# A change to a kernel

A Trainium2 kernel in Tile for eight cores. Each change is traced through the code before it is run; then its result is given, and at the end why.

## The inputs

From the reference program:

~~~python
D_MODEL = 1024
BATCH = 1
SEQ = 512
DEPTH = 1
EPS = 1e-6
SSM_EXPAND = 2
D_INNER = SSM_EXPAND * D_MODEL
SSM_HEAD_DIM = 64
N_SSM_HEADS = D_INNER // SSM_HEAD_DIM
N_SSM_GROUPS = 4
D_STATE = 128
SSM_CONV = 4
SSM_CHUNK = 128
CONV_DIM = D_INNER + 2 * N_SSM_GROUPS * D_STATE
D_SC = D_MODEL
SC_CONV = 3
N_ATT_HEADS = 16
ATT_HEAD_DIM = 64
ATT_V_DIM = 64
Q_LORA = 384
KV_LORA = 256
N_IDX_HEADS = 8
D_IDX = 64
TOPK_MAX = 256
Q_BLOCK = 128
ATT_SCALE = ATT_HEAD_DIM ** -0.5
IDX_SCALE = (N_IDX_HEADS * D_IDX) ** -0.5
N_EXPERT_GROUPS = 4
EXPERTS_PER_GROUP = 4
N_EXPERTS = N_EXPERT_GROUPS * EXPERTS_PER_GROUP
D_EXPERT = 512
TOP_K_EXPERTS = 2
SPLIT_SIZES = (D_INNER, CONV_DIM, N_SSM_HEADS,
               D_SC, D_SC, D_SC,
               Q_LORA, KV_LORA, D_IDX, N_IDX_HEADS,
               D_MODEL, D_MODEL, D_MODEL)
SPLIT_POINTS = tuple(int(v) for v in np.cumsum(SPLIT_SIZES)[:-1])
N_IN = int(sum(SPLIT_SIZES))
F32 = jnp.float32
~~~

The reference program's inputs, by name, type and shape, before any split over the cores:

~~~text
x: bfloat16 [1, 512, 1024]
norm1_g: bfloat16 [1, 1024]
w_in: bfloat16 [1, 1024, 12008]
ssm_conv_w: bfloat16 [1, 4, 3072]
ssm_conv_b: bfloat16 [1, 3072]
ssm_dt_bias: bfloat16 [1, 32]
ssm_a_log: bfloat16 [1, 32]
ssm_d: bfloat16 [1, 32]
ssm_norm_g: bfloat16 [1, 2048]
ssm_w_out: bfloat16 [1, 2048, 1024]
sc_conv_w: bfloat16 [1, 3, 1024]
sc_w_out: bfloat16 [1, 1024, 1024]
att_q_norm_g: bfloat16 [1, 384]
att_kv_norm_g: bfloat16 [1, 256]
idx_k_norm_g: bfloat16 [1, 64]
att_w_uq: bfloat16 [1, 384, 16, 64]
idx_w_q: bfloat16 [1, 384, 8, 64]
att_w_uk: bfloat16 [1, 16, 64, 256]
att_w_uv: bfloat16 [1, 16, 256, 64]
att_w_out: bfloat16 [1, 1024, 1024]
mix_w_out: bfloat16 [1, 1024, 1024]
norm2_g: bfloat16 [1, 1024]
moe_w_group: bfloat16 [1, 1024, 4]
moe_b_group: bfloat16 [1, 4]
moe_w_expert: bfloat16 [1, 1024, 16]
moe_b_expert: bfloat16 [1, 16]
moe_w_gate: bfloat16 [1, 16, 1024, 512]
moe_w_up: bfloat16 [1, 16, 1024, 512]
moe_w_down: bfloat16 [1, 16, 512, 1024]
final_norm_g: bfloat16 [1024]
~~~

## The kernel

This version passes the check below. Parts that the changes do not touch are left out, as marked.

~~~python
from concourse import mybir
import concourse.bass as bass
from concourse.masks import make_identity
AF = mybir.ActivationFunctionType
ALU = mybir.AluOpType
AX = mybir.AxisListType
bf = mybir.dt.bfloat16
f16 = mybir.dt.float16
f32 = mybir.dt.float32
G = [list(range(8))]
ALL = ("core_a", "core_b", "hbm")
EPS = 1e-6
DBG = None
def input_shard_spec():
    return {
        "sc_conv_w": (None, None, ALL),
        "ssm_d": (None, ALL),
        "moe_w_gate": (None, ALL, None, None),
        "moe_w_up": (None, ALL, None, None),
        "moe_w_down": (None, ALL, None, None),
    }
def kernel(tc, ins, outs):
# ... lines 23 to 25 left out
    V, S, P, T, D = nc.vector, nc.scalar, nc.gpsimd, nc.tensor, nc.sync
    W = ins["w_in"]
    def dbg(name, ap):
        if DBG is None:
            return
        t = nc.dram_tensor(name, list(ap.shape), ap.dtype)
        DBG[name] = 1
        D.dma_start(out=t[tuple(slice(None) for _ in ap.shape)], in_=ap)
    def exchange(dst, src, **kw):
        with tc.collective(replica_groups=G, shared_outs=[dst], sems=1) as cc:
            (recv,) = cc.sems
            inc = cc.remote_dma_broadcast_einops(dst, src, remote_sem=recv, **kw)
            cc.wait_inc(recv, inc, acquire=[dst])
    with tc.sbuf_pool(name="ov", bufs=1) as ov, tc.sbuf_pool(name="sb", bufs=1) as pool, \
            tc.sbuf_pool(name="wk", bufs=2) as wk, tc.psum_pool(name="ps", bufs=4) as pp, tc.manual_schedule(engines={mybir.EngineType.SP, mybir.EngineType.Pool}):
        def psum(tag, dt=f32, n=512):
            return pp.tile([128, n], dt, name="ps_" + tag, tag=tag, bufs=dict(p=3, l=2, t=2, o=1)[tag])
        def psa(dt=f32, n=512, tag="p"):
            return psum(tag, dt, n)
        def psb(dt=f32, n=512):
            return psum("l", dt, n)
        def sb(shape, dt, name, tag=None):
            if isinstance(tag, int):
                return ov.tile(shape, dt, name=name, offset=tag)
            return pool.tile(shape, dt, name=name, tag=tag or name)
        def tmpf(shape=(128, 512), dt=f32):
            return wk.tile(list(shape), dt, name="tmpf", tag="tmpf", bufs=6)
        def urgent():
            g = tc.high_priority()
            g.__enter__()
            return lambda: g.__exit__(None, None, None)
        def after(dma, ins):
            tc.add_manual_dep(dma.ins, ins.ins.name, mybir.DependencyInfo(
                mybir.DependencyClass.Sync, mybir.DependencyReason.DATA), reason="bulk load behind an exchange")
# ... lines 60 to 62 left out
        S.dma_start(out=g1[:], in_=ins["norm1_g"][0:1, :].to_broadcast([64, 1024]))
# ... lines 64 to 68 left out
        hi, lo = slice(64, 128), slice(0, 64)
        def wcols(t, at, off, n, step):
            return D.dma_start(out=t[:, :, at:at + n],
                        in_=W[0, :, bass.ds(step + off, n)].rearrange("(k p) n -> p k n", p=128))
# ... lines 73 to 89 left out
        P.dma_start(out=prm[8:12, :], in_=cw[0, :, bass.ds((pid // 2) * 128 + 2048, 128)])
        P.dma_start(out=prm[12:16, :], in_=cw[0, :, bass.ds((pid // 2) * 128 + 2560, 128)])
# ... lines 92 to 99 left out
        def rstd(dst, ss, inv, n, np_=slice(0, 128)):
            V.tensor_scalar(out=dst, in0=ss, scalar1=inv, scalar2=EPS, op0=ALU.mult, op1=ALU.add)
            P.tensor_tensor(out=dst, in0=dst, in1=mhalf[np_].to_broadcast([np_.stop - np_.start, n]), op=ALU.pow)
# ... lines 103 to 116 left out
        def send(n, dst, src, **kw):
            inc = cc.remote_dma_broadcast_einops(dst, src, remote_sem=cc.sems[n], **kw)
            cc.wait_inc(cc.sems[n], inc, acquire=[dst])
# ... lines 120 to 128 left out
        for hl in range(2):
# ... lines 130 to 134 left out
        P.dma_start(out=prm[16:18, :], in_=cb[0, bass.ds(pid * 256, 256)].rearrange("(j p) -> j p", p=128))
        P.dma_start(out=prm[18:19, :], in_=cb[0:1, bass.ds((pid // 2) * 128 + 2048, 128)])
        P.dma_start(out=prm[19:20, :], in_=cb[0:1, bass.ds((pid // 2) * 128 + 2560, 128)])
        P.dma_start(out=prm[20:23, :], in_=ins["sc_conv_w"][0])
        P.dma_start(out=prm[23:39, :], in_=ins["ssm_norm_g"][0].rearrange("(j p) -> j p", p=128))
# ... lines 140 to 146 left out
        for hl in range(2):
# ... lines 148 to 162 left out
        P.affine_select(out=cmask[64:128, :], in_=cmask[64:128, :], compare_op=ALU.is_ge, fill=-1e30, base=192,
                        pattern=[[-1, 704]], channel_multiplier=1)
        P.affine_select(out=cmask[0:64, :], in_=cmask[0:64, :], compare_op=ALU.is_ge, fill=-1e30, base=448,
                        pattern=[[-1, 704]], channel_multiplier=1)
        tri = sb([128, 128], f32, "tri")
        P.affine_select(out=tri[:], in_=ones32[:], compare_op=ALU.is_ge, fill=0.0, base=0,
                        pattern=[[1, 128]], channel_multiplier=-1)
        P.iota(iota[:], pattern=[[1, 128]], base=-1024, channel_multiplier=0, allow_small_or_imprecise_dtypes=True)
        dtx = sb([128, 3, 32], f32, "dtx")
        V.tensor_tensor(out=dtx[hi, 0], in0=pl[hi, 328:360], in1=gkv[hi, 320:352], op=ALU.add)
        V.tensor_scalar(out=dtx[hi, 1], in0=dtx[hi, 0], scalar1=-1.0, scalar2=None, op0=ALU.mult)
        V.tensor_tensor(out=dtx[hi, 1], in0=dtx[hi, 1], in1=dtx[hi, 0], op=ALU.min)
        widx = sb([128, 8], f32, "widx")
        V.tensor_scalar(out=widx[hi], in0=pl[hi, 320:328], scalar1=512.0 ** -0.5, scalar2=None, op0=ALU.mult)
        V.tensor_scalar(out=widx[lo], in0=pl[lo, 384:392], scalar1=512.0 ** -0.5, scalar2=None, op0=ALU.mult)
# ... lines 178 to 180 left out
        V.scalar_tensor_tensor(out=knf[hi], in0=pl[hi, 256:320], scalar=rsl[hi, 0:1], in1=gkv[hi, 256:320],
                               op0=ALU.mult, op1=ALU.mult)
        kst = sb([128, 2, 2, 64], f16, "kst")
        V.tensor_copy(kst[hi, 0], knf[hi].unsqueeze(1).to_broadcast([64, 2, 64]))
        V.tensor_tensor(out=kst[hi, 1], in0=knf[hi].unsqueeze(1).to_broadcast([64, 2, 64]), in1=kst[hi, 0], op=ALU.subtract)
        kvf = tmpf([128, 256])
        V.scalar_tensor_tensor(out=kvf[hi], in0=pl[hi, 0:256], scalar=rsl[hi, 1:2], in1=gkv[hi, 0:256],
                               op0=ALU.mult, op1=ALU.mult)
        kvs = tmpf([128, 2, 256], f16)
        V.tensor_copy(kvs[hi, 0, :], kvf[hi])
        V.tensor_tensor(out=kvs[hi, 1, :], in0=kvf[hi], in1=kvs[hi, 0, :], op=ALU.subtract)
# ... lines 192 to 194 left out
        for hl in range(2):
# ... lines 196 to 203 left out
        V.scalar_tensor_tensor(out=cqf[:], in0=pl[lo, 0:384], scalar=rsl[lo, 2:3], in1=gq[:], op0=ALU.mult, op1=ALU.mult)
        cqs = tmpf([64, 2, 384], f16)
        V.tensor_copy(cqs[:, 0, :], cqf[:])
        V.tensor_tensor(out=cqs[:, 1, :], in0=cqf[:], in1=cqs[:, 0, :], op=ALU.subtract)
        pt = psum("t", f16, 384)
        for hl in range(2):
# ... lines 210 to 214 left out
        S.activation(dtx[hi, 1], dtx[hi, 1], AF.Ln, bias=ones32[hi, 0:1])
        dd = sb([128, 2, 32], f32, "dd")
        V.scalar_tensor_tensor(out=dd[hi, 0], in0=dtx[hi, 0], scalar=0.0, in1=dtx[hi, 1], op0=ALU.max, op1=ALU.add)
        V.scalar_tensor_tensor(out=dd[hi, 1], in0=dd[hi, 0], scalar=-1.0, in1=dtx[hi, 2], op0=ALU.mult, op1=ALU.mult)
# ... lines 219 to 225 left out
        after(D.dma_start(out=wqi[:], in_=ins["idx_w_q"][0].rearrange("(k p) h d -> p k (h d)", p=128)), gate_h)
        after(wcols(wS, 256, 4096, 128, (pid // 2) * 128), gate_h)
        wuq = sb([128, 3, 1024], bf, "wuq", 14976)
        after(D.dma_start(out=wuq[:], in_=ins["att_w_uq"][0].rearrange("(k p) h d -> p k (h d)", p=128)), gate_kv)
# ... lines 230 to 236 left out
        wuv = sb([128, 16, 2, 64], bf, "wuv", 77824)
# ... lines 238 to 241 left out
        for h in range(2):
            D.dma_start(out=g2[h * 64:h * 64 + 64, :],
                        in_=ins["norm2_g"][0:1, h * 512:h * 512 + 512].to_broadcast([64, 512]))
            D.dma_start(out=gf[h * 64:h * 64 + 64, :],
                        in_=ins["final_norm_g"][h * 512:h * 512 + 512].unsqueeze(0).to_broadcast([64, 512]))
            D.dma_start(out=x2own[h * 64:h * 64 + 64, :],
                        in_=ins["x"][0, bass.ds(pid * 64, 64), h * 512:h * 512 + 512])
# ... lines 249 to 251 left out
        br = sb([128, 20], bf, "br")
        D.dma_start(out=br[:, 0:4], in_=ins["moe_b_group"][0:1, :].to_broadcast([128, 4]))
        D.dma_start(out=br[:, 4:20], in_=ins["moe_b_expert"][0:1, :].to_broadcast([128, 16]))
        def wfull(src, n, name, at):
            t = sb([128, n, 1024], bf, name, at)
            for j in range(0, n, 2):
                D.dma_start(out=t[:, j:j + 2, :],
                            in_=ins[src][0, j * 128:(j + 2) * 128, :].rearrange("(k p) n -> p k n", p=128))
            return t
        def proj(wt, off, gates=(None, None)):
            ps = psum("p")
            i = 0
            for hl in range(2):
                for k in range(8):
                    m = T.matmul(ps[:], wt[:, k, off:off + 128], hA[:, :, hl, k, :], start=(i == 0), stop=(i == 15))
                    if k == 0 and gates[hl] is not None:
                        after(m, gates[hl])
                    i += 1
            return ps
        def conv_silu(ps, taps, bias, dst):
            u = tmpf()
            S.activation(u[:], ps[:], AF.Identity, scale=hpar[:, taps[3]:taps[3] + 1], bias=hpar[:, bias:bias + 1])
            yield
            for j in range(1, 4):
                V.scalar_tensor_tensor(out=u[:, j:512], in0=ps[:, 0:512 - j], scalar=hpar[:, taps[3 - j]:taps[3 - j] + 1],
                                       in1=u[:, j:512], op0=ALU.mult, op1=ALU.add)
                yield
            th = tmpf()
            S.activation(th[:], u[:], AF.Tanh)
            yield
            V.scalar_tensor_tensor(out=dst, in0=th[:], scalar=1.0, in1=u[:], op0=ALU.add, op1=ALU.mult)
            yield
        def chain(*gens):
            for g in gens:
                yield from g
        def run(g, n=None):
            while n is None or n > 0:
                try:
                    next(g)
                except StopIteration:
                    return
                n = None if n is None else n - 1
        xsT = sb([128, 2, 512], f32, "xsT", 135168)
        BT = sb([128, 512], f32, "BT")
        CT = sb([128, 512], f32, "CT")
# ... lines 297 to 300 left out
        T.transpose(pt[:, 0:39], prm[:], idb[0:39, 0:39])
        par = sb([128, 39], f32, "par")
        V.tensor_copy(par[:], pt[:, 0:39])
        hpar = sb([128, 20], f32, "hpar")
        V.tensor_scalar(out=hpar[:], in0=par[:, 0:20], scalar1=0.5, scalar2=None, op0=ALU.mult)
        cv0 = conv_silu(ps_x0, [0, 2, 4, 6], 16, xsT[:, 0, :])
        run(cv0, 2)
        done = urgent()
        pqi = psum("l")
        for h in range(8):
            i = 0
            for hl in range(2):
                for k in range(3):
                    for b0 in (0, 64):
                        pe_qi = T.matmul(pqi[b0:b0 + 64, h * 64:(h + 1) * 64], wqi[:, k, h * 64:(h + 1) * 64],
                                 cqT[:, hl, k, :], start=(i == 0), stop=(i == 5), skip_group_check=True)
                    i += 1
        stk = sb([128, 8, 64], f16, "stk")
        stkf = stk[:].rearrange("p a b -> p (a b)")
        S.activation(stkf, pqi[:], AF.Copy)
        V.tensor_tensor(out=stkf[64:128], in0=pqi[64:128, :], in1=stkf[64:128], op=ALU.subtract)
        done()
        run(cv0, 1)
        score = sb([128, 256], f32, "score")
        V.tensor_copy(score[:], cmask[:, bass.ds(448 - pid * 64, 256)])
        ps_x1 = proj(wS, 128, (None, pe_qi))
        def dots(hp):
            done = urgent()
            pd = psum("l")
            for j in range(2):
                h = hp * 2 + j
                for idx in range(2):
                    for half in range(2):
                        T.matmul(pd[half * 64:half * 64 + 64, j * 256:(j + 1) * 256], stk[:, h, :],
                                 kvA[:, half * 4:half * 4 + 4, idx, :], start=(idx == 0), stop=(idx == 1),
                                 skip_group_check=True)
            rl = tmpf()
            S.activation(rl[:], pd[:], AF.Relu)
            for j in range(2):
                h = hp * 2 + j
                V.scalar_tensor_tensor(out=score[:], in0=rl[:, j * 256:(j + 1) * 256], scalar=widx[:, h:h + 1],
                                       in1=score[:], op0=ALU.mult, op1=ALU.add)
            done()
        for hp in range(4):
            dots(hp)
            if hp < 2:
                run(cv0, 1)
        dbg("d_score", score[:])
        run(cv0)
        cv1 = conv_silu(ps_x1, [1, 3, 5, 7], 17, xsT[:, 1, :])
        top = sb([128, 128], f32, "top")
        work = sb([128, 256], f32, "work")
        def topk():
            cur = score
            for r in range(16):
                with tc.high_priority():
                    V.max(out=top[:, r * 8:(r + 1) * 8], in_=cur[:])
                yield
                if r < 15:
                    with tc.high_priority():
                        V.match_replace(out=work[:], in_to_replace=top[:, r * 8:(r + 1) * 8], in_values=cur[:], imm_value=-3e38)
                    cur = work
                    yield
        tk_gen = topk()
        def weave(a, b):
            for _ in b:
                run(a, 1)
        def att_q():
            pqT = psum("l")
            for m in range(8):
                i = 0
                for hl in range(2):
                    for k in range(3):
                        T.matmul(pqT[:, m * 64:(m + 1) * 64], wuq[:, k, m * 128:(m + 1) * 128], cqT[:, hl, k, :],
                                 start=(i == 0), stop=(i == 5))
                        i += 1
            S.activation(qsf[:, 0], pqT[:], AF.Copy)
            yield
            V.tensor_tensor(out=qsf[:, 1], in0=pqT[:], in1=qsf[:, 0], op=ALU.subtract)
            yield
        qs = sb([128, 2, 8, 64], f16, "qs", "T2a")
        qsf = qs[:].rearrange("p a b c -> p a (b c)")
        ql = sb([128, 2, 2, 8, 2, 64], f16, "ql", 90112)
        def q_lat(rt, par_):
            pl_ = psum("l")
            b0 = par_ * 64
            for hp in range(8):
                for hl in range(2):
                    T.matmul(pl_[:, hp * 64:(hp + 1) * 64], wuk[b0:b0 + 64, hp, rt * 128:(rt + 1) * 128],
                             qs[b0:b0 + 64, hl, hp, :], start=(hl == 0), stop=(hl == 1))
            plv = pl_[:].rearrange("p (a b) -> p a b", a=8)
            S.activation(ql[:, rt, 0, :, par_, :], plv, AF.Copy)
            yield
            V.tensor_tensor(out=ql[:, rt, 1, :, par_, :], in0=plv, in1=ql[:, rt, 0, :, par_, :], op=ALU.subtract)
            yield
        idd = sb([64, 8], f32, "idd")
# ... lines 397 to 401 left out
        def dt_part():
# ... lines 403 to 406 left out
            for c in range(4):
                T.matmul(ps[:, c * 8:c * 8 + 8], ddA[:, 2 * c:2 * c + 2, :].rearrange("p a b -> p (a b)"), idd[:],
                         start=True, stop=True)
            V.tensor_copy(ddk[:].rearrange("p a b -> p (a b)"), ps[:, 0:32])
            yield
            ps = psum("t", f32, 64)
            T.matmul(ps[:, 0:16], tri[:], ddk[:, :, 4:8], start=True, stop=True)
            T.matmul(ps[:, 16:32], ones32[:], ddk[:, :, 4:8], start=True, stop=True)
            V.tensor_copy(cs[:].rearrange("p a b -> p (a b)"), ps[:, 0:16])
            V.tensor_copy(cend[:].rearrange("p a b -> p (a b)"), ps[:, 16:32])
            yield
            V.tensor_tensor(out=dte[:], in0=cend[:], in1=cs[:], op=ALU.subtract)
            S.activation(dte[:], dte[:], AF.Exp)
            S.activation(dend[:], cend[:], AF.Exp)
            yield
        zs = sb([128, 2, 512], f32, "zs", 139264)
        def zpart(j, ps):
            th = tmpf()
            S.activation(th[:], ps[:], AF.Tanh, scale=0.5)
            yield
            V.scalar_tensor_tensor(out=zs[:, j, :], in0=th[:], scalar=1.0, in1=ps[:], op0=ALU.add, op1=ALU.mult)
            yield
        kvt = sb([128, 2, 4, 256], f16, "kvt", 153600)
        def kv_tok():
            for hl in range(2):
                pt = psum("t", f16, 1024)
                for kt in range(4):
                    for rt in range(2):
                        for b in range(2):
                            T.transpose(pt[b * 64:b * 64 + 64, kt * 256 + rt * 128:kt * 256 + rt * 128 + 128],
                                        kvA[:, 2 * kt + b, 2 + 2 * hl + rt, :], id16[:])
                S.activation(kvt[:, hl].rearrange("p a b -> p (a b)"), pt[:], AF.Copy)
                yield
        ps_B = proj(wS, 256, (pe_qi, None))
        weave(tk_gen, cv1)
        run(tk_gen, 2)
        aq = att_q()
        run(aq, 1)
        ps_C = proj(wS, 384)
        weave(tk_gen, chain(aq, conv_silu(ps_B, [8, 9, 10, 11], 18, BT[:])))
        run(tk_gen, 2)
        ql00, ql01, ql10, ql11 = q_lat(0, 0), q_lat(0, 1), q_lat(1, 0), q_lat(1, 1)
        run(ql00, 1)
        run(ql01, 1)
        ps_z = proj(wS, 512)
        weave(tk_gen, chain(ql00, ql01, conv_silu(ps_C, [12, 13, 14, 15], 19, CT[:])))
        run(tk_gen, 2)
        run(ql10, 1)
        run(ql11, 1)
        ps_z1 = proj(wS, 640)
        wao = wfull("att_w_out", 8, "wao", 49152)
        weave(tk_gen, chain(ql10, ql11, zpart(0, ps_z)))
        wso = wfull("ssm_w_out", 16, "wso", 0)
        run(tk_gen, 3)
        dtp = dt_part()
        run(dtp, 2)
        ps_s0 = proj(wX, 0)
        weave(tk_gen, chain(zpart(1, ps_z1), dtp))
        for _ in kv_tok():
            pass
        ps_s1 = proj(wX, 128)
        run(tk_gen)
        scc = tmpf()
        S.activation(scc[:], ps_s0[:], AF.Copy)
        vp = sb([128, 514], f32, "vp")
        V.memset(vp[:, 0:2], 0.0)
        V.tensor_tensor(out=vp[:, 2:514], in0=scc[:], in1=ps_s1[:], op=ALU.mult)
        id232 = sb([128, 2, 2, 64], f32, "id232")
        V.tensor_copy(id232[:], id32[:].rearrange("p (a t) -> p a t", a=2).unsqueeze(2).to_broadcast([128, 2, 2, 64]))
        idsh = sb([128, 128], f32, "idsh")
        V.memset(idsh[:], 0.0)
# ... lines 478 to 480 left out
        def selw(idn, a):
            return (id232 if idn is id32 else id216)[:, a].rearrange("p a b -> p (a b)")
        done = urgent()
        pt = psum("t")
        for a in range(2):
            T.matmul(pt[:, a * 128:(a + 1) * 128], selw(id32, a), top[:], start=True, stop=True)
        done()
        ps_s2 = proj(wX, 256)
        done = urgent()
        tab = tmpf([128, 256])
        V.tensor_copy(tab[:], pt[:, 0:256])
        cand = sb([128, 129], f32, "cand")
        V.tensor_tensor(out=cand[:, 0:127], in0=tab[:, 0:127], in1=tab[:, 254:127:-1], op=ALU.min)
# ... lines 494 to 496 left out
        V.tensor_reduce(out=thr[:], in_=cand[:], axis=AX.X, op=ALU.max)
        V.tensor_scalar(out=thr[:], in0=thr[:], scalar1=-1e29, scalar2=None, op0=ALU.max)
        ctr = sb([128, 2], f32, "ctr")
        gt = tmpf([128, 256])
        V.tensor_scalar(out=gt[:], in0=score[:], scalar1=thr[:, 0:1], scalar2=0.0, op0=ALU.is_gt, op1=ALU.add, accum_out=ctr[:, 0:1])
        eq = tmpf([128, 256])
        V.tensor_scalar(out=eq[:], in0=score[:], scalar1=thr[:, 0:1], scalar2=0.0, op0=ALU.is_equal, op1=ALU.add, accum_out=ctr[:, 1:2])
        pc = psum("t", f32, 2)
        for a in range(2):
            T.matmul(pc[:, 0:1], selw(id32, a), ctr[:, 0:1], start=(a == 0), stop=False)
        T.matmul(pc[:, 0:1], idsh[:], ctr[:, 1:2], start=False, stop=True)
        pos = tmpf([128, 256])
        V.tensor_tensor_scan(out=pos[:], data0=eq[:], data1=eq[:], initial=0.0, op0=ALU.add, op1=ALU.bypass)
        base = sb([128, 1], f32, "base")
        V.tensor_copy(base[:], pc[:, 0:1])
        V.tensor_scalar(out=pos[:], in0=pos[:], scalar1=base[:, 0:1], scalar2=128.0, op0=ALU.add, op1=ALU.is_le)
        V.tensor_tensor(out=eq[:], in0=eq[:], in1=pos[:], op=ALU.mult)
        sel = sb([128, 256], f16, "sel")
        V.tensor_tensor(out=sel[:], in0=eq[:], in1=gt[:], op=ALU.add)
        pm = psum("l")
        for a in range(2):
            T.matmul(pm[:, a * 256:(a + 1) * 256], selw(id16, a), sel[:], start=True, stop=True)
        mneg = sb([128, 512], f32, "mneg", "T2a")
        V.tensor_scalar(out=mneg[:], in0=pm[:], scalar1=1e30, scalar2=-1e30, op0=ALU.mult, op1=ALU.add)
# ... lines 521 to 526 left out
        def side():
# ... lines 528 to 530 left out
            for c2 in range(2):
# ... lines 532 to 536 left out
                for c in range(2 * c2, 2 * c2 + 2):
                    V.tensor_tensor(out=xdt[:, c], in0=pt[:, (c % 2) * 256:(c % 2) * 256 + 256].rearrange("p (h d) -> p h d", h=4),
                                    in1=ddk[:, c, 0:4].unsqueeze(2).to_broadcast([128, 4, 64]), op=ALU.mult)
                yield
            P.tensor_tensor(out=xde[:, 0:3], in0=xdt[:, 0:3],
                            in1=dte[:, 0:3, :].unsqueeze(3).to_broadcast([128, 3, 4, 64]), op=ALU.mult)
            Bk = sb([128, 3, 128], f32, "Bk", 126976)
            pt = psum("p")
            for c in range(3):
                T.transpose(pt[:, c * 128:(c + 1) * 128], BT[:, c * 128:(c + 1) * 128], id32[:])
            S.activation(Bk[:].rearrange("p a b -> p (a b)"), pt[:, 0:384], AF.Copy)
            yield
            cbm = sb([128, 4, 128], f32, "cbm")
            ps = psum("p")
            for c in range(4):
                T.matmul(ps[:, c * 128:(c + 1) * 128], BT[:, c * 128:(c + 1) * 128], CT[:, c * 128:(c + 1) * 128],
                         start=True, stop=True)
            V.tensor_tensor(out=cbm[:], in0=ps[:].rearrange("p (a b) -> p a b", a=4),
                            in1=tri[:].unsqueeze(1).to_broadcast([128, 4, 128]), op=ALU.mult)
            yield
            vc = tmpf()
            S.activation(vc[:], vp[:, 2:514], AF.Copy, scale=par[:, 22:23])
            for j in range(2):
                V.scalar_tensor_tensor(out=vc[:], in0=vp[:, j:j + 512], scalar=par[:, 20 + j:21 + j], in1=vc[:],
                                       op0=ALU.mult, op1=ALU.add)
            V.tensor_tensor(out=us[:, :, 0, :], in0=vc[:].rearrange("p (s t) -> p s t", s=8),
                            in1=ps_s2[:].rearrange("p (s t) -> p s t", s=8), op=ALU.mult)
            yield
            for c in range(3):
                ps = psum("p", f32, 256)
                T.matmul(ps[:, 0:256], Bk[:, c, :], xde[:, c].rearrange("p a b -> p (a b)"), start=True, stop=True)
                psv = ps[:, 0:256].rearrange("p (a b) -> p a b", a=4)
                if c == 0:
                    V.tensor_copy(st[:, 0], psv)
                else:
                    V.tensor_tensor(out=st[:, c], in0=st[:, c - 1],
                                    in1=dend[:, c, :].unsqueeze(2).to_broadcast([128, 4, 64]), op=ALU.mult)
                    V.tensor_tensor(out=st[:, c], in0=st[:, c], in1=psv, op=ALU.add)
            yield
            def decay(h):
                dec = ov.tile([128, 512], f32, name="dec%d" % h, offset=81920 + (h % 2) * 4096)
                Cd = ov.tile([128, 512], f32, name="Cd%d" % h, offset=81920 + (h % 2) * 4096 + 2048)
                ps = psum("p")
                for c in range(4):
                    T.matmul(ps[:, c * 128:(c + 1) * 128], ddk[:, c, 4 + h:5 + h].to_broadcast([128, 128]), tri[:],
                             start=True, stop=True)
                for c in range(4):
                    V.tensor_scalar(out=dec[:, c * 128:(c + 1) * 128], in0=ps[:, c * 128:(c + 1) * 128],
                                    scalar1=cs[:, c, h:h + 1], scalar2=0.0, op0=ALU.subtract, op1=ALU.min)
                S.activation(dec[:], dec[:], AF.Exp)
                P.tensor_tensor(out=dec[:], in0=dec[:], in1=cbm[:].rearrange("p a b -> p (a b)"), op=ALU.mult)
                S.activation(Cd[:], ps[:], AF.Exp)
                P.tensor_tensor(out=Cd[:], in0=Cd[:], in1=CT[:], op=ALU.mult)
                return dec, Cd
            for j in range(2):
                dcs = []
                for h2 in range(2):
                    dcs.append(decay(2 * j + h2))
                    yield
                    ps = proj(wX, 384 + (2 * j + h2) * 128) if 2 * j + h2 < 3 else None
                    if ps is not None:
                        S.activation(us[:, :, 1 + 2 * j + h2, :], ps[:].rearrange("p (s t) -> p s t", s=8), AF.Tanh, scale=0.5)
                    yield
                ps = psum("p")
                for c in range(4):
                    cs_ = slice(c * 128, (c + 1) * 128)
                    for h2 in range(2):
                        T.matmul(ps[h2 * 64:h2 * 64 + 64, cs_], xdt[:, c, 2 * j + h2, :], dcs[h2][0][:, cs_],
                                 start=True, stop=(c == 0), skip_group_check=True)
                    if c > 0:
                        for h2 in range(2):
                            T.matmul(ps[h2 * 64:h2 * 64 + 64, cs_], st[:, c - 1, 2 * j + h2, :], dcs[h2][1][:, cs_],
                                     start=False, stop=True, skip_group_check=True)
                yt = tmpf()
                V.scalar_tensor_tensor(out=yt[:], in0=xsT[:, j, :], scalar=dskip[:, j:j + 1], in1=ps[:],
                                       op0=ALU.mult, op1=ALU.add)
                V.scalar_tensor_tensor(out=ygs[:, :, j, :], in0=yt[:].rearrange("p (s t) -> p s t", s=8), scalar=0.5,
                                       in1=zs[:, j, :].rearrange("p (s t) -> p s t", s=8), op0=ALU.mult, op1=ALU.mult)
                yield
            exchange(ygA[:], ygs[:], rearrange="R p S a f -> S p R a f")
            exchange(uA[:], us[:], rearrange="R p S a f -> S p R a f")
            wco = wfull("sc_w_out", 8, "wco", 32768)
            yield
            yield
            done = urgent()
            ygf = ygA[:].rearrange("p r a t -> p (r a) t")
            sq = sb([128, 16, 64], f32, "sq", 81920)
            S.activation(sq[:], ygf, AF.Square)
            pg = psum("p", f32, 4)
            for g in range(4):
                for k in range(4):
                    T.matmul(pg[0:64, g:g + 1], sq[:, g * 4 + k, :], ones32[:, 0:1], start=(k == 0), stop=(k == 3),
                             skip_group_check=True)
            ssg = sb([64, 4], f32, "ssg")
            V.tensor_scalar(out=ssg[:], in0=pg[0:64, 0:4], scalar1=1.0 / 512, scalar2=EPS, op0=ALU.mult, op1=ALU.add)
            P.tensor_tensor(out=ssg[:], in0=ssg[:], in1=mhalf[0:64].to_broadcast([64, 4]), op=ALU.pow)
            ygn = sb([128, 16, 64], f32, "ygn", 135168)
            P.tensor_tensor(out=ygn[:], in0=ygf, in1=par[:, 23:39].unsqueeze(2).to_broadcast([128, 16, 64]), op=ALU.mult)
            done()
            yield
            done = urgent()
            dg = sb([64, 4, 64], f32, "dg")
            V.tensor_tensor(out=dg[:], in0=id32[0:64, 0:64].unsqueeze(1).to_broadcast([64, 4, 64]),
                            in1=ssg[:].unsqueeze(2).to_broadcast([64, 4, 64]), op=ALU.mult)
            pg = psum("p", f32, 256)
            T.matmul(pg[:, 0:256], ones32[0:64, :], dg[:].rearrange("p a b -> p (a b)"), start=True, stop=True)
            V.tensor_tensor(out=ygn[:].rearrange("p (g k) t -> p g k t", g=4), in0=ygn[:].rearrange("p (g k) t -> p g k t", g=4),
                            in1=pg[:, 0:256].rearrange("p (g t) -> p g t", g=4).unsqueeze(2).to_broadcast([128, 4, 4, 64]), op=ALU.mult)
            done()
            yield
            with tc.high_priority():
                yg2 = split(ygn[:], "yg2", 139264)
            yield
            rY = tmpf([128, 8, 64])
            for _ in outproj(wso, lambda k: yg2[:, :, k, :], 16, "pp", rY):
                yield
            V.scalar_tensor_tensor(out=mg[:], in0=uA[:, :, 1, :], scalar=1.0, in1=rY[:],
                                   op0=ALU.add, op1=ALU.mult)
            u2 = split(uA[:, :, 0, :], "u2", 110592)
            yield
            tmp = tmpf([128, 8, 64])
            for _ in outproj(wco, lambda k: u2[:, :, k, :], 8, "pp", tmp):
                yield
            V.scalar_tensor_tensor(out=tmp[:], in0=uA[:, :, 2, :], scalar=1.0, in1=tmp[:],
                                   op0=ALU.add, op1=ALU.mult)
            V.tensor_tensor(out=mg[:], in0=mg[:], in1=tmp[:], op=ALU.add)
            yield
        def split(src, name, tag):
            t = sb([128, 2] + list(src.shape[1:]), f16, name, tag)
            S.activation(t[:, 0], src, AF.Copy)
            V.tensor_tensor(out=t[:, 1], in0=src, in1=t[:, 0], op=ALU.subtract)
            return t
        def outproj(w, rhs, n, banks, res):
            pss = [psum(t) for t in banks]
            for dt in range(8):
                at = dt % 4 * 128
                for k in range(n):
                    T.matmul(pss[dt // 4][:, at:at + 128], w[:, k, dt * 128:(dt + 1) * 128], rhs(k),
                             start=(k == 0), stop=(k == n - 1), skip_group_check=True)
                if dt % 4 == 3:
                    pv = pss[dt // 4][:].rearrange("p (a x t) -> p a x t", a=4, x=2)
                    rv = res[:, dt - 3:dt + 1, :]
                    S.activation(rv, pv[:, :, 1, :], AF.Copy)
                    V.tensor_tensor(out=rv, in0=rv, in1=pv[:, :, 0, :], op=ALU.add)
                if dt % 2:
                    yield
        mg = sb([128, 8, 64], f32, "mg", "x_own")
        po = psum("o")
        def attention():
            def logits(hp):
                pl = psum("l")
                i = 0
                for rt in range(2):
                    for (a, b) in ((0, 0), (0, 1), (1, 0)):
                        T.matmul(pl[:], ql[:, rt, a, hp].rearrange("p a b -> p (a b)"), kvA[:, :, 2 + 2 * b + rt, :],
                                 start=(i == 0), stop=(i == 5))
                        i += 1
                lg = tmpf()
                V.scalar_tensor_tensor(out=lg[:], in0=pl[:], scalar=0.125, in1=mneg[:], op0=ALU.mult, op1=ALU.add)
                mx = wk.tile([128, 1], f32, name="mx", tag="mx", bufs=2)
                V.tensor_reduce(out=mx[:], in_=lg[:], axis=AX.X, op=ALU.max, negate=True)
                sm = wk.tile([128, 1], f32, name="sm", tag="sm", bufs=2)
                S.activation(lg[:], lg[:], AF.Exp, bias=mx[:, 0:1], accum_out=sm[:])
                return lg, sm
            def probs(lg, sm):
                V.reciprocal(sm[:], sm[:])
                pr = wk.tile([128, 2, 512], f16, name="pr", tag="pr", bufs=2)
                S.activation(pr[:, 0], lg[:], AF.Copy, scale=sm[:, 0:1])
                V.scalar_tensor_tensor(out=pr[:, 1], in0=lg[:], scalar=sm[:, 0:1], in1=pr[:, 0], op0=ALU.mult, op1=ALU.subtract)
                return pr
            pend = logits(0)
            yield
            for hp in range(8):
                pr = probs(*pend)
                if hp < 7:
                    pend = logits(hp + 1)
                yield
                if hp % 2 == 0:
                    pT = ov.tile([128, 2, 4, 256], f16, name="pT%d" % hp, offset=98304 + (hp // 2 % 2) * 4096)
                pt = psum("t", f16, 1024)
                for hl in range(2):
                    for kt in range(4):
                        T.transpose(pt[:, hl * 512 + kt * 128:hl * 512 + (kt + 1) * 128], pr[:, hl, kt * 128:(kt + 1) * 128], id16[:])
                S.activation(pT[:, :, :, (hp % 2) * 128:(hp % 2) * 128 + 128],
                             pt[:].rearrange("p (x a b) -> p x a b", x=2, a=4), AF.Copy)
                yield
                if hp % 2 == 1:
                    ps = psum("t")
                    for rt in range(2):
                        i = 0
                        for (a, b) in ((0, 0), (0, 1), (1, 0)):
                            for kt in range(4):
                                T.matmul(ps[:, rt * 256:rt * 256 + 256], kvt[:, a, kt, rt::2], pT[:, b, kt, :],
                                         start=(i == 0), stop=(i == 11), skip_group_check=True)
                                i += 1
                    psv = ps[:].rearrange("p (r n) -> p r n", r=2)
                    ol = tmpf([128, 2, 2, 256], f16)
                    S.activation(ol[:, 0], psv, AF.Copy)
                    V.tensor_tensor(out=ol[:, 1], in0=psv, in1=ol[:, 0], op=ALU.subtract)
                    yield
                    for h in range(hp * 2 - 2, hp * 2 + 2):
                        pa, c = h % 2, (h % 4) * 64
                        i = 0
                        for hl in range(2):
                            for rt in range(2):
                                T.matmul(po[pa * 64:pa * 64 + 64, (h // 2) * 64:(h // 2) * 64 + 64], wuv[:, h, rt, :],
                                         ol[:, hl, rt, c:c + 64], start=(i == 0), stop=(i == 3), skip_group_check=True)
                                i += 1
                    yield
        att = attention()
        sd = side()
        run(att, 1)
        run(sd, 4)
        while True:
            n = object()
            a = next(sd, n)
            b = next(att, n)
            if a is n and b is n:
                break
        wmx = wfull("mix_w_out", 8, "wmx", 65536)
        oT = split(po[:], "oT", 108544)
        tmp2 = tmpf([128, 8, 64])
        run(outproj(wao, lambda k: oT[:, :, k * 64:(k + 1) * 64], 8, "ll", tmp2))
        V.scalar_tensor_tensor(out=tmp2[:], in0=uA[:, :, 3, :], scalar=1.0, in1=tmp2[:],
                               op0=ALU.add, op1=ALU.mult)
        V.tensor_tensor(out=mg[:], in0=mg[:], in1=tmp2[:], op=ALU.add)
        mgs = sb([128, 2, 8, 64], f16, "mgs", 106496)
        V.tensor_scalar(out=mgs[:, 0], in0=mg[:], scalar1=0.5, scalar2=None, op0=ALU.mult)
        V.scalar_tensor_tensor(out=mgs[:, 1], in0=mg[:], scalar=0.5, in1=mgs[:, 0], op0=ALU.mult, op1=ALU.subtract)
        wgu = sb([128, 2, 2, 8, 512], bf, "wgu", 0)
        wd = sb([128, 2, 4, 1024], bf, "wd", 32768)
        for e in range(2):
            D.dma_start(out=wgu[:, 0, e], in_=ins["moe_w_gate"][0, e].rearrange("(k p) n -> p k n", p=128))
            D.dma_start(out=wgu[:, 1, e], in_=ins["moe_w_up"][0, e].rearrange("(k p) n -> p k n", p=128))
            D.dma_start(out=wd[:, e], in_=ins["moe_w_down"][0, e].rearrange("(k p) n -> p k n", p=128))
        px = psa()
        i = 0
        for r in range(8):
            for hl in range(2):
                for dh in range(2):
                    T.matmul(px[dh * 64:dh * 64 + 64, :], mgs[:, hl, r, :], wmx[:, r, dh * 512:(dh + 1) * 512],
                             start=(i == 0), stop=(i == 15), skip_group_check=True)
                i += 1
        x2 = sb([128, 512], f32, "x2", 98304)
        V.tensor_tensor(out=x2[:], in0=x2own[:], in1=px[:], op=ALU.add)
        dbg("d_x2", x2[:])
        def rownorm(src, name):
            ss = sb([128, 1], f32, "ss" + name)
            junk = tmpf([128, 1024], f16)
            S.activation(junk[:, 0:512], src, AF.Square, accum_out=ss[:])
            ps = psa(f32, 4)
            for a in range(2):
                T.matmul(ps[:, 0:1], selw(id32, a), ss[:], start=(a == 0), stop=(a == 1))
            rs = sb([128, 1], f32, "rs" + name)
            V.tensor_copy(rs[:], ps[:, 0:1])
            rstd(rs[:], rs[:], 1.0 / 1024, 1)
            return rs
        rs2 = rownorm(x2[:], "2")
        h2 = sb([128, 512], f32, "h2", "CT")
        V.scalar_tensor_tensor(out=h2[:], in0=x2[:], scalar=rs2[:, 0:1], in1=g2[:], op0=ALU.mult, op1=ALU.mult)
        h2s = sb([128, 2, 512], f16, "h2s", "cbm")
        V.tensor_copy(h2s[:, 0, :], h2[:])
        V.tensor_tensor(out=h2s[:, 1, :], in0=h2[:], in1=h2s[:, 0, :], op=ALU.subtract)
        h2T = sb([128, 2, 4, 2, 64], f16, "h2T", "BT")
        for hl in range(2):
            pt = psa(f16, 512)
            for j in range(4):
                T.transpose(pt[:, j * 128:(j + 1) * 128], h2s[:, hl, j * 128:(j + 1) * 128], id16[:])
            V.tensor_copy(h2T[:, hl].rearrange("p a b c -> p (a b c)"), pt[:])
        h2A = sb([128, 8, 512], f16, "h2A", 49152)
        cA = sb([128, 8, 16], f32, "cA")
        mcoll = tc.collective(replica_groups=G, shared_outs=[h2A[:], cA[:]], sems=2)
        mcc = mcoll.__enter__()
        inc_ = mcc.remote_dma_broadcast_einops(h2A[:], h2s[:, 0, :], remote_sem=mcc.sems[0], repeat="R p f -> S p R f")
        mcc.wait_inc(mcc.sems[0], inc_, acquire=[h2A[:]])
        ps = psum("t", f32, 20)
        i = 0
        for hl in range(2):
            for j in range(4):
                for dh in range(2):
                    for b0 in (0, 64):
                        T.matmul(ps[b0:b0 + 64, 0:20], h2T[:, hl, j, dh, :], wr[:, dh * 4 + j, :],
                                 start=(i == 0), stop=(i == 15), skip_group_check=True)
                    i += 1
        lr = sb([128, 20], f32, "lr")
        V.tensor_tensor(out=lr[:], in0=ps[:, 0:20], in1=br[:], op=ALU.add)
        ngm = sb([128, 1], f32, "ngm")
        V.tensor_reduce(out=ngm[:], in_=lr[:, 0:4], axis=AX.X, op=ALU.max, negate=True)
        ge = sb([128, 4], f32, "ge")
        gs = sb([128, 1], f32, "gs")
        S.activation(ge[:], lr[:, 0:4], AF.Exp, bias=ngm[:, 0:1], accum_out=gs[:])
        goff = sb([128, 4], f32, "goff")
        V.tensor_scalar(out=goff[:], in0=lr[:, 0:4], scalar1=ngm[:, 0:1], scalar2=0.0, op0=ALU.add, op1=ALU.is_ge)
        V.tensor_scalar(out=goff[:], in0=goff[:], scalar1=1e30, scalar2=-1e30, op0=ALU.mult, op1=ALU.add)
        el = sb([128, 16], f32, "el")
        V.tensor_tensor(out=el[:].rearrange("p (a b) -> p a b", a=4),
                        in0=lr[:, 4:20].rearrange("p (a b) -> p a b", a=4),
                        in1=goff[:].unsqueeze(2).to_broadcast([128, 4, 4]), op=ALU.add)
        t8 = sb([128, 8], f32, "t8")
        V.max(out=t8[:], in_=el[:])
        nm1 = sb([128, 1], f32, "nm1")
        V.tensor_scalar(out=nm1[:], in0=t8[:, 0:1], scalar1=-1.0, scalar2=None, op0=ALU.mult)
# ... lines 839 to 842 left out
        V.tensor_scalar(out=e2[:], in0=e2[:], scalar1=1.0, scalar2=gs[:, 0:1], op0=ALU.add, op1=ALU.mult)
        V.reciprocal(e2[:], e2[:])
        V.tensor_scalar(out=ee[:], in0=ee[:], scalar1=e2[:, 0:1], scalar2=None, op0=ALU.mult)
        comb = sb([128, 16], f32, "comb")
        V.scalar_tensor_tensor(out=comb[:], in0=el[:], scalar=t8[:, 1:2], in1=ee[:], op0=ALU.is_ge, op1=ALU.mult)
        dbg("d_comb", comb[0:64, :])
        inc_ = mcc.remote_dma_broadcast_einops(cA[:], comb[:], remote_sem=mcc.sems[1], repeat="R p f -> S p R f")
        mcc.wait_inc(mcc.sems[1], inc_, acquire=[cA[:]])
        mcoll.__exit__(None, None, None)
        tris = sb([64, 2, 64], f32, "tris")
        V.tensor_tensor(out=tris[:], in0=tri[0:64, 0:64].unsqueeze(1).to_broadcast([64, 2, 64]),
                        in1=id32[0:64, 0:64].unsqueeze(1).to_broadcast([64, 2, 64]), op=ALU.subtract)
        c2 = sb([128, 2, 8], f32, "c2")
        V.tensor_copy(c2[:], cA[:, :, bass.ds(pid * 2, 2)].rearrange("p r e -> p e r"))
        m2 = sb([128, 2, 8], f32, "m2")
        V.tensor_scalar(out=m2[:], in0=c2[:], scalar1=0.0, scalar2=None, op0=ALU.is_gt)
        ps = psum("t", f32, 32)
        T.matmul(ps[:, 0:16], tris[:].rearrange("p a b -> p (a b)"), m2[0:64].rearrange("p a b -> p (a b)"), start=True, stop=True)
        T.matmul(ps[:, 16:32], ones32[0:64, :], m2[0:64].rearrange("p a b -> p (a b)"), start=True, stop=True)
        pre = sb([128, 2, 2, 8], f32, "pre")
        V.tensor_copy(pre[:].rearrange("p a b c -> p (a b c)"), ps[:, 0:32])
        c16 = sb([128, 2, 8], f16, "c16")
        S.activation(c16[:], c2[:], AF.Copy)
        inc = sb([128, 2, 8], f32, "inc")
        for e in range(2):
            V.tensor_tensor_scan(out=inc[:, e], data0=pre[:, 1, e], data1=pre[:, 1, e], initial=0.0, op0=ALU.add, op1=ALU.bypass)
        slot = sb([128, 2, 8], f32, "slot")
        V.tensor_tensor(out=slot[:], in0=inc[:], in1=pre[:, 1], op=ALU.subtract)
        V.tensor_tensor(out=slot[:], in0=slot[:], in1=pre[:, 0], op=ALU.add)
        V.scalar_tensor_tensor(out=slot[:], in0=m2[:], scalar=-1024.0, in1=slot[:], op0=ALU.mult, op1=ALU.add)
        cnt = sb([1, 1], mybir.dt.int32, "cnt")
        V.tensor_tensor(out=cnt[:], in0=inc[0:1, 0, 7:8], in1=inc[0:1, 1, 7:8], op=ALU.max)
        oh = sb([128, 8, 2, 128], f16, "oh", 81920)
# ... lines 876 to 881 left out
        def experts(p):
# ... lines 883 to 888 left out
            for r in range(8):
                for j in range(4):
                    for dh in range(2):
                        k = dh * 4 + j
                        T.matmul(pgs[k // 2][:, (k % 2) * 256:(k % 2) * 256 + 256], h2A[dh * 64:dh * 64 + 64, r, j * 128:(j + 1) * 128],
                                 oh[dh * 64:dh * 64 + 64, r].rearrange("p a b -> p (a b)"), start=(r == 0 and k % 2 == 0), stop=(r == 7),
                                 skip_group_check=True)
            for q in range(4):
                dst = gT[:, 2 * q:2 * q + 2].rearrange("p a b c -> p (a b c)")
                if q % 2:
                    V.tensor_copy(dst, pgs[q][:])
                else:
                    S.activation(dst, pgs[q][:], AF.Copy)
            pt = psum("t", f16, 1024)
            for e in range(2):
# ... lines 904 to 909 left out
            V.tensor_copy(gts[:], pc[:, 0:2])
            S.activation(ohT[:].rearrange("p a b -> p (a b)"), pt[:], AF.Copy)
            for e in range(2):
                pg = psum("p")
                pu = psum("p")
                for i, pd in enumerate((pg, pu)):
                    for m in range(4):
                        for k in range(8):
                            T.matmul(pd[:, m * 128:(m + 1) * 128], wgu[:, i, e, k, m * 128:(m + 1) * 128], gT[:, k, e, :],
                                     start=(k == 0), stop=(k == 7))
                s1 = tmpf()
                S.activation(s1[:], pg[:], AF.Silu)
                V.tensor_tensor(out=hid[:, e].rearrange("p a b -> p (a b)"), in0=s1[:], in1=pu[:], op=ALU.mult)
            for e in range(2):
                for h in range(2):
# ... lines 925 to 930 left out
                    else:
                        S.activation(dst, ps[:], AF.Copy, scale=gts[:, e:e + 1])
            for dt in range(8):
                ps = psum("p")
# ... lines 935 to 940 left out
                elif dt % 2:
                    S.activation(dst, src, AF.Copy)
                else:
                    V.tensor_copy(dst, src)
# ... lines 945 to 952 left out
        for dh in range(2):
            for j in range(4):
                for r in range(8):
                    T.matmul(px[dh * 64:dh * 64 + 64, j * 128:(j + 1) * 128], moA[:, r, dh * 4 + j, :], idb[:],
                             start=(r == 0), stop=(r == 7), skip_group_check=True)
        x3 = sb([128, 512], f32, "x3", 126976)
        V.tensor_tensor(out=x3[:], in0=x2[:], in1=px[:], op=ALU.add)
        rs3 = rownorm(x3[:], "3")
        yo = sb([128, 512], bf, "yo", "T1")
        V.scalar_tensor_tensor(out=yo[:], in0=x3[:], scalar=rs3[:, 0:1], in1=gf[:], op0=ALU.mult, op1=ALU.mult)
# ... lines 963 to 968 left out
~~~

## The check

Each version is built for the chip and then run in the instruction-level simulator with its race detector on. The run must end, and the outputs must be finite and agree with the reference within bounds. A version can fail by a data race, a semaphore race, a deadlock, NaN or inf, wrong values, a read of memory that it has not written, or a refusal by the build. The simulator fills memory that was never written with NaN and refuses most reads of bytes that still belong to an earlier tile. Tile gives a tile its slot at its first write; tiles of one tag take their slots in the order in which the code first writes them, while other ready work may be reordered; a deadlock over slots is found when the kernel is built. The race detector takes semaphore waits and drains, with what follows from them, as order. Queue order serves between TensorE's matmuls and transposes, except in the row-tile case below; on another engine it does not order a compute instruction's write after an earlier compute instruction's read, whatever the distance. It also counts as data races, when nothing orders them, two engines on one PSUM bank and 32-partition quadrant, reads included; two matmuls from different row tiles of one tiling mode into one bank and quadrant; and two Pool instructions in which different Q7 cores both read or both write the same 16 partitions, the cores being counted from each operand's start partition. A wait on an engine's compute instruction covers its earlier compute instructions. Most reads of SBUF or PSUM bytes last written under another tensor's name are refused, padding included.

## Change 1, to the kernel above

~~~diff
--- before.py
+++ after.py
@@ -616,12 +616,13 @@
             exchange(ygA[:], ygs[:], rearrange="R p S a f -> S p R a f")
             exchange(uA[:], us[:], rearrange="R p S a f -> S p R a f")
             wco = wfull("sc_w_out", 8, "wco", 32768)
-            yield
-            yield
+            yield "X"
             done = urgent()
             ygf = ygA[:].rearrange("p r a t -> p (r a) t")
             sq = sb([128, 16, 64], f32, "sq", 81920)
             S.activation(sq[:], ygf, AF.Square)
+            ygn = sb([128, 16, 64], f32, "ygn", 135168)
+            P.tensor_tensor(out=ygn[:], in0=ygf, in1=par[:, 23:39].unsqueeze(2).to_broadcast([128, 16, 64]), op=ALU.mult)
             pg = psum("p", f32, 4)
             for g in range(4):
                 for k in range(4):
@@ -630,8 +631,6 @@
             ssg = sb([64, 4], f32, "ssg")
             V.tensor_scalar(out=ssg[:], in0=pg[0:64, 0:4], scalar1=1.0 / 512, scalar2=EPS, op0=ALU.mult, op1=ALU.add)
             P.tensor_tensor(out=ssg[:], in0=ssg[:], in1=mhalf[0:64].to_broadcast([64, 4]), op=ALU.pow)
-            ygn = sb([128, 16, 64], f32, "ygn", 135168)
-            P.tensor_tensor(out=ygn[:], in0=ygf, in1=par[:, 23:39].unsqueeze(2).to_broadcast([128, 16, 64]), op=ALU.mult)
             done()
             yield
             done = urgent()
@@ -704,13 +703,38 @@
                 S.activation(pr[:, 0], lg[:], AF.Copy, scale=sm[:, 0:1])
                 V.scalar_tensor_tensor(out=pr[:, 1], in0=lg[:], scalar=sm[:, 0:1], in1=pr[:, 0], op0=ALU.mult, op1=ALU.subtract)
                 return pr
+            def pair(hp, pT):
+                ps = psum("t")
+                for rt in range(2):
+                    i = 0
+                    for (a, b) in ((0, 0), (0, 1), (1, 0)):
+                        for kt in range(4):
+                            T.matmul(ps[:, rt * 256:rt * 256 + 256], kvt[:, a, kt, rt::2], pT[:, b, kt, :],
+                                     start=(i == 0), stop=(i == 11), skip_group_check=True)
+                            i += 1
+                psv = ps[:].rearrange("p (r n) -> p r n", r=2)
+                ol = tmpf([128, 2, 2, 256], f16)
+                S.activation(ol[:, 0], psv, AF.Copy)
+                V.tensor_tensor(out=ol[:, 1], in0=psv, in1=ol[:, 0], op=ALU.subtract)
+                yield 'O%d' % hp
+                for h in range(hp * 2 - 2, hp * 2 + 2):
+                    pa, c = h % 2, (h % 4) * 64
+                    i = 0
+                    for hl in range(2):
+                        for rt in range(2):
+                            T.matmul(po[pa * 64:pa * 64 + 64, (h // 2) * 64:(h // 2) * 64 + 64], wuv[:, h, rt, :],
+                                     ol[:, hl, rt, c:c + 64], start=(i == 0), stop=(i == 3), skip_group_check=True)
+                            i += 1
+                yield 'V%d' % hp
             pend = logits(0)
             yield
             for hp in range(8):
                 pr = probs(*pend)
                 if hp < 7:
                     pend = logits(hp + 1)
-                yield
+                yield 'P%d' % hp
+                if hp % 2 == 0 and hp:
+                    yield from pair(hp - 1, pT)
                 if hp % 2 == 0:
                     pT = ov.tile([128, 2, 4, 256], f16, name="pT%d" % hp, offset=98304 + (hp // 2 % 2) * 4096)
                 pt = psum("t", f16, 1024)
@@ -719,40 +743,22 @@
                         T.transpose(pt[:, hl * 512 + kt * 128:hl * 512 + (kt + 1) * 128], pr[:, hl, kt * 128:(kt + 1) * 128], id16[:])
                 S.activation(pT[:, :, :, (hp % 2) * 128:(hp % 2) * 128 + 128],
                              pt[:].rearrange("p (x a b) -> p x a b", x=2, a=4), AF.Copy)
-                yield
-                if hp % 2 == 1:
-                    ps = psum("t")
-                    for rt in range(2):
-                        i = 0
-                        for (a, b) in ((0, 0), (0, 1), (1, 0)):
-                            for kt in range(4):
-                                T.matmul(ps[:, rt * 256:rt * 256 + 256], kvt[:, a, kt, rt::2], pT[:, b, kt, :],
-                                         start=(i == 0), stop=(i == 11), skip_group_check=True)
-                                i += 1
-                    psv = ps[:].rearrange("p (r n) -> p r n", r=2)
-                    ol = tmpf([128, 2, 2, 256], f16)
-                    S.activation(ol[:, 0], psv, AF.Copy)
-                    V.tensor_tensor(out=ol[:, 1], in0=psv, in1=ol[:, 0], op=ALU.subtract)
-                    yield
-                    for h in range(hp * 2 - 2, hp * 2 + 2):
-                        pa, c = h % 2, (h % 4) * 64
-                        i = 0
-                        for hl in range(2):
-                            for rt in range(2):
-                                T.matmul(po[pa * 64:pa * 64 + 64, (h // 2) * 64:(h // 2) * 64 + 64], wuv[:, h, rt, :],
-                                         ol[:, hl, rt, c:c + 64], start=(i == 0), stop=(i == 3), skip_group_check=True)
-                                i += 1
-                    yield
+                yield 'T%d' % hp
+            yield from pair(7, pT)
         att = attention()
         sd = side()
         run(att, 1)
         run(sd, 4)
-        while True:
-            n = object()
-            a = next(sd, n)
-            b = next(att, n)
-            if a is n and b is n:
+        at = None
+        for at in sd:
+            if at == "X":
                 break
+            print(at, next(att, None))
+        tail = tc.manual_schedule(engines={mybir.EngineType.PE, mybir.EngineType.DVE, mybir.EngineType.Activation})
+        tail.__enter__()
+        for g, n in ((att, 1), (sd, 1), (att, 1), (att, 1), (sd, 1), (att, 1), (sd, 1), (att, 2), (att, 1),(sd, 1), (att, 1), (sd, 1), (att, 1), (sd, 1), (att, 1), (sd, 8), (att, 1)):
+            for _ in range(n):
+                print(g is att, next(g, "end"))
         wmx = wfull("mix_w_out", 8, "wmx", 65536)
         oT = split(po[:], "oT", 108544)
         tmp2 = tmpf([128, 8, 64])
@@ -763,6 +769,7 @@
         mgs = sb([128, 2, 8, 64], f16, "mgs", 106496)
         V.tensor_scalar(out=mgs[:, 0], in0=mg[:], scalar1=0.5, scalar2=None, op0=ALU.mult)
         V.scalar_tensor_tensor(out=mgs[:, 1], in0=mg[:], scalar=0.5, in1=mgs[:, 0], op0=ALU.mult, op1=ALU.subtract)
+        tail.__exit__(None, None, None)
         wgu = sb([128, 2, 2, 8, 512], bf, "wgu", 0)
         wd = sb([128, 2, 4, 1024], bf, "wd", 32768)
         for e in range(2):
~~~

### Trace

1. The diff, hunk by hunk.
 - Hunk 1: two `yield`s become one `yield "X"`. `ygn` (offset 135168) and its Pool multiply move ahead of the `pg` matmuls.
 - Hunk 2: the old `ygn` lines, which followed the Pool `pow`, go.
 - Hunk 3: a generator `pair(hp, pT)` takes over the value product (`psum("t")`, `ol` in tag `tmpf`) and the `wuv` product into `po`. Yields get labels, and `pair(hp - 1, pT)` runs at even `hp`.
 - Hunk 4: the inline odd-`hp` block goes; `yield from pair(7, pT)` ends `attention`.
 - Hunk 4 also: the driver loop becomes a loop up to "X", then `manual_schedule` on PE, DVE and Activation with a fixed list of steps.
 - Hunk 5: `tail.__exit__` follows `mgs`.

2. Does the driver execute every step? The printed yields of `side`: 2 (`c2`), `Bk` 3, `cbm` 4, `vc` 5, `st` 6, then five for each `j`, so 16, then "X" as 17. `run(sd, 4)` takes four, so yields 5 to 16 give 12 attention steps.
 The attention yields after the first are P0 T0 P1 T1 P2 O1 V1 T2 P3 T3 P4 O3 (12), then V3 T4 P5 T5 P6 O5 V5 T6 P7 T7 O7 V7 (12).
 The list gives `att` 1+1+1+1+2+1+1+1+1+1+1 = 12 steps, the last being V7. The final `wuv` matmuls precede that yield, so `po` is complete. Lines 528-530 and 532-536 are left out; an extra yield there would only advance attention.

3. Does `side` finish? After "X" come S1 (`sq`, `ygn`, `ssg`), S2 (`dg`), S3 (`yg2`), S4 to S7 (`outproj(wso)` at dt 1, 3, 5, 7), S8 (`mg`, `u2`), S9 to S12 (`outproj(wco)`), S13 (the last `mg` add), then the end: 14 calls. The list has seven single calls and `(sd, 8)`, 15 in all, and `next(g, "end")` absorbs the spare one. Breaking out of `for at in sd` does not close the generator, because `sd` still names it.

4. Is `pT` the right tile at each delayed pair? At hp=0 the guard `hp % 2 == 0 and hp` skips it. At hp=2, `pair(1, pT)` runs before `pT` is rebound, so it receives pT0 at 98304, whose halves were filled at T0 and T1. Then pT2 takes 102400. At hp=4 `pair(3, pT2)` runs, then pT4 takes 98304, whose readers in `pair(1)` came two pairs before. At hp=6 it is `pair(5, pT4)`; the end uses pT6. Inside `pair`, hp is odd, and `range(hp * 2 - 2, hp * 2 + 2)` gives heads 0-3, 4-7, 8-11, 12-15, as the old block did.

5. Do the `wk` rings hold with the delay? At P2, `pr` 2 is written; `pair(1)` intervenes; T2 reads it; `pr` 3 comes at P3. That is one live tile at a time in two slots. `sm` and `mx`: `probs` finishes with the old `sm` before `logits` writes the next one. Nothing waits on a later reader.

6. Could PE, DVE and Activation in fixed order deadlock over PSUM slots? Tag `t` (2): each `pt` is copied by Activation in its own step. Each `ps` of `pair` is read by Activation and DVE before 'O'. At most one is pending when the next is written. Tag `l` (2): `logits(6)` at P5 and `logits(7)` at P6 are each read by `lg` in the same step; the final "ll" comes after both.
 Tag `p` (3): S1's `pg` is read by `ssg` in S1 and S2's `pg` in S2. `outproj(wso)` then uses two from S4 to S7, and no attention step takes `p`. Both are evacuated at dt=3 and dt=7, before `outproj(wco)` starts. `px` comes later. Every release thus precedes, in code order, the write that needs it.

7. And `tmpf` (6)? In the tail lg5 is read at P5, lg6 at P6, and lg7 is written at P6 and read at P7. ol5 lives from O5 to V5, `rY` from S5 to S8, ol7 from O7 to V7, `tmp` from S10 to S13. The crowd at S10 to S13 is ol7 and `tmp`, with `rY` gone. V7, which frees ol7, comes after `(sd, 8)`, but no allocation in that stretch needs its slot. `tmp2` follows. Two or three live tiles fit six slots.

8. Does holding PE for S1 form a loop through the exchange? PE's `pg` matmuls wait for `sq`, which needs `ygA`. The source `ygs` is written by `V.scalar_tensor_tensor(out=ygs[:, :, j, :]` in yields before "X", and `us` by `V.tensor_tensor` and the Tanh there. Neither needs a tail instruction. V3's operands `ol` and `wuv` likewise come from earlier code. The wait delays T4 without a cycle.

9. `ygn` earlier: bytes 135168 to 139264 are exactly those of `xsT`. Its last reader is `in0=xsT[:, j, :]` at j=1, ahead of the exchange, so the release of `xsT` is an earlier event on DVE that Tile waits for. On Pool the order is now `ygn`, then `ssg` pow. They share no output, both start at partition 0, and so each Q7 core serves the same partitions in both. The operands are SBUF, legal for Pool. S2's DVE multiply reads `ygn` after the full [128,16,64] write.

10. Other overlaps of explicit offsets.
 - `sq` 81920 to 86016 covers dec and Cd of even h, whose PE reads end at the j=1 block.
 - `yg2` 139264 to 143360 covers `zs`, last read for `ygs`.
 - `wmx` 65536 to 81920 covers `wuv` at 77824; its DMA is written after V7, the last `wuv` reader.
 - `wmx` is also first on the SP queue ahead of `wgu`, and nothing it waits for needs `wgu`.
 - `mgs` ends at 108544, `oT` at 110592, where `u2` begins; the second pT buffer ends at 106496. These do not meet.

11. PSUM accumulation with new interleaving. `outproj` yields only after odd dt, where both column groups are closed (`stop=(k == n - 1)`). The Trainium skill's page on PSUM says that a new start clears written-bits over the whole bank on the 32-partition quadrants that the matmul writes, which hurts only an open group there; T6 and T7 write other banks in between. In `po`, head groups run one after another with four matmuls each, and no other matmul touches that bank in between. Cross-engine reads of a bank are full tile dependencies, which Tile turns into waits.

12. Contexts and names. `urgent()` is closed by `done()` before every yield in S1 and S2, so no attention step runs inside it. `split` and `po` exist before the generators run. `print` emits nothing. `tail` is entered inside the outer `manual_schedule` of SP and Pool and is exited before it. Whether a nested call replaces the outer engine set is not shown; if Pool or SP became free, their data waits would remain.

13. Weighing. The step counts come out exact, the rings have room in the forced order, and no tail instruction feeds an earlier wait. The riskiest new access is Pool's early write of `ygn` over `xsT`, closed by the `yt` read sitting before the exchanges. The remaining doubt is a build deadlock from the forced order, which steps 6 to 8 argue against. The forecast is a pass.

Verdict before the run: it passes the check (chance of passing: 77 in 100).

### Result

The version read memory that it had not written, or went out of bounds.

~~~text
concourse.bass_interp.WorkerFailure: Worker process crashed during simulation: 2 (exit code 1), 3 (exit code 1), 4 (exit code 1), 5 (exit code 1), 6 (exit code 1)
Worker 2 raised RuntimeError: Attempt to read data for psum tensor ps_o_1006 (id: 34) accessed memory that's potentially conflicting with
- ps_o_205 (line 42, id: 3)
(The other workers' errors are in this exception's `raised`, and on stderr.)
~~~

## Trying a fix

Worker 2's message says that a read of `ps_o_1006` met bytes still under the earlier `ps_o_205`. Tag `o` has one slot, and the printed reader is `split(po[:], "oT", 108544)`. After `run(att, 1)`, `attention` has 24 yields, P0 to V7. The loop up to "X" takes 12 and ends at O3. The tail list holds nine `(att, 1)` and one `(att, 2)`: 11 steps, not the 12 of step 2, so it ends at O7. The `wuv` matmuls for heads 12 to 15 are never emitted, and `po` columns 384 to 511 stay unwritten. The `for g, n in` line is at fault. A repair must supply one more attention step before `split`; the last entry is nearest. The `sd` entries give 14 calls, exactly enough.

~~~diff
--- before.py
+++ after.py
@@ -757,5 +757,5 @@
         tail = tc.manual_schedule(engines={mybir.EngineType.PE, mybir.EngineType.DVE, mybir.EngineType.Activation})
         tail.__enter__()
-        for g, n in ((att, 1), (sd, 1), (att, 1), (att, 1), (sd, 1), (att, 1), (sd, 1), (att, 2), (att, 1),(sd, 1), (att, 1), (sd, 1), (att, 1), (sd, 1), (att, 1), (sd, 8), (att, 1)):
+        for g, n in ((att, 1), (sd, 1), (att, 1), (att, 1), (sd, 1), (att, 1), (sd, 1), (att, 2), (att, 1),(sd, 1), (att, 1), (sd, 1), (att, 1), (sd, 1), (att, 1), (sd, 8), (att, 2)):
             for _ in range(n):
                 print(g is att, next(g, "end"))
~~~

The last entry now runs O7 and V7, so all sixteen heads write `po` before `split` reads it. V7 needs only `ol` and `wuv`, both ready, and takes no new slot; `wmx`, written over `wuv`, follows it and waits for it. The version already built, so a slot deadlock is unlikely. A race that the crash hid, perhaps around the early `ygn` or the nested schedule, is the remaining doubt. Chance of passing: 85 in 100.

The patched version passed the check.

The pass confirms that one more attention step was all that was missing, and so that the loop up to "X" takes 12, a count that rested on left-out lines 528-530 and 532-536 holding no `yield`. The patch cures the fault and gives up no part of the change. `run(att)` after the list would also serve. The moved `ygn` was not tested alone, and the patched version was not run on a chip.

## Why change 1 failed

Deciding rule, from the check: most reads of bytes last written under another tensor's name are refused.

The old `while True` driver called both generators until both were exhausted, which protected the last `wuv` matmuls whatever the number of yields.

On a chip the code gives harm: four heads would be replaced by stale PSUM.

The trace in hindsight. Step 2 went wrong: "The list gives `att` 1+1+1+1+2+1+1+1+1+1+1 = 12 steps, the last being V7." The need, 12 after O3, was counted correctly; the supply was not. Pairing each entry of the tuple with V3, T4, P5, T5, P6 O5, V5, T6, P7, T7, O7 would have shown V7 left over.

Step 3 miscounts too: there are six single `sd` calls plus `(sd, 8)`, with no spare. That is harmless, because the thirteenth call already emits the last `mg` add.

Steps 7 and 10 inherit the error: the `att` step after `(sd, 8)` is O7, not V7, so ol7 is not live during S10 to S13, and "written after V7" describes matmuls that were never emitted. In the patched version V7 is emitted, and `wmx` does follow it. Step 13's "The step counts come out exact" falls for the failing version.

To carry over. When a drain-to-exhaustion loop over generators is replaced by a fixed list of `next` calls, either drain each generator after the list, before its results are used, or write each entry of the list against the yield it reaches and check that no work is left, since `next(g, "end")` does not object to a generator left unfinished.
